# A change to a kernel

A Trainium2 kernel in raw Bass. Each change is traced through the code before it is run; then its result is given, and at the end why.

## The inputs

From the reference program:

~~~python
D_MODEL = 2048
BATCH = 1
SEQ = 256
DEPTH = 1
DEC_BATCH = 8
DEC_SEQ = 8
PAST_LEN = 1024
PAGE_SIZE = 128
N_HEADS = 16
HEAD_DIM = 64
KV_HEADS = 4
NSA_WIDTH = N_HEADS * HEAD_DIM
KV_WIDTH = KV_HEADS * HEAD_DIM
ROT_DIM = HEAD_DIM // 4
ROPE_THETA = 500000.0
L_CMP = 32
STRIDE = 16
CMP_R = L_CMP // STRIDE
CMP_HIDDEN = 128
L_SEL = 64
SEL_RATIO = L_SEL // STRIDE
SEL_INNER = (L_SEL - L_CMP) // STRIDE + 1
TOP_N = 16
WINDOW = 512
WIN_QB = 128
SEL_QB = 32
SGU_WIDTH = D_MODEL // 2
SGU_GROUPS = 8
SGU_GROUP_DIM = SGU_WIDTH // SGU_GROUPS
CHUNK = 128
MIX_WIDTH = NSA_WIDTH + SGU_WIDTH
IN_COLS = NSA_WIDTH + 6 * KV_WIDTH + 3 * N_HEADS + 2 * SGU_WIDTH
N_MEM = 256
MEM_HEADS = 4
MEM_HEAD_DIM = 128
MEM_WIDTH = MEM_HEADS * MEM_HEAD_DIM
N_GROUPS = 4
EXPERTS_PER_GROUP = 4
N_EXPERTS = N_GROUPS * EXPERTS_PER_GROUP
TOP_K_IN_GROUP = 2
EXPERT_FF = 512
EPS = 1e-6
NEG_INF = -1e30
BIG = 1e9
kernel_name = 'nsa_gmlp_hybrid_step'
~~~

The reference program's inputs, by name, type and shape:

~~~text
x_prompt: float32 [1, 256, 2048]
x_sample: float32 [8, 8, 2048]
cache_cmp_k: float32 [1, 80, 128, 4, 64]
cache_cmp_v: float32 [1, 80, 128, 4, 64]
cache_sel_k: float32 [1, 80, 128, 4, 64]
cache_sel_v: float32 [1, 80, 128, 4, 64]
cache_win_k: float32 [1, 8, 512, 4, 64]
cache_win_v: float32 [1, 8, 512, 4, 64]
cache_mem_k: float32 [1, 8, 256, 4, 128]
cache_mem_v: float32 [1, 8, 256, 4, 128]
page_table: int32 [8, 8]
mem_prompt: float32 [1, 256, 2048]
w_in: float32 [1, 2048, 4656]
g_attn_norm: float32 [1, 2048]
pe_cmp_k: float32 [1, 32, 64]
w_cmp_k1: float32 [1, 2048, 128]
w_cmp_k2: float32 [1, 128, 64]
pe_cmp_v: float32 [1, 32, 64]
w_cmp_v1: float32 [1, 2048, 128]
w_cmp_v2: float32 [1, 128, 64]
g_sgu_v: float32 [1, 1024]
w_sgu: float32 [1, 8, 128, 128]
b_sgu: float32 [1, 8, 128]
g_nsa_out: float32 [1, 1024]
g_sgu_out: float32 [1, 1024]
w_out: float32 [1, 2048, 2048]
g_mem_norm: float32 [1, 2048]
g_mem_src: float32 [1, 2048]
w_mem_q: float32 [1, 2048, 512]
w_mem_k: float32 [1, 2048, 512]
w_mem_v: float32 [1, 2048, 512]
w_mem_o: float32 [1, 512, 2048]
g_moe_norm: float32 [1, 2048]
w_router_group: float32 [1, 2048, 4]
w_router_expert: float32 [1, 2048, 16]
w_exp_gate: float32 [1, 16, 2048, 512]
w_exp_up: float32 [1, 16, 2048, 512]
w_exp_down: float32 [1, 16, 512, 2048]
g_final: float32 [2048]
~~~

## The kernel

This version passes the check below. Parts that the changes do not touch are left out, as marked.

~~~python
from contextlib import ExitStack, contextmanager
import concourse.bass as bass
import numpy as np
from concourse import mybir
F32 = mybir.dt.float32
I32 = mybir.dt.int32
ALU = mybir.AluOpType
ACT = mybir.ActivationFunctionType
AX = mybir.AxisListType.X
D = 2048
P = 128
KC = D // P
SEQ = 256
NB = 8
NT = 8
NS = NB * NT
PAST = 1024
PAGE = 128
NPG = PAST // PAGE
NH = 16
HD = 64
NG = 4
NJ = NH // NG
KVW = NG * HD
ROT = 16
STRIDE = 16
CH = 128
NSUB = PAST // STRIDE
NCS = NSUB - 1
NSUBP = SEQ // STRIDE
NCP = NSUBP - 1
# ... lines 32 to 36 left out
SG = 8
IN_COLS = 4656
NMEM = 256
MH = 4
# ... lines 41 to 53 left out
TOK = SEQ + NS
# ... lines 55 to 58 left out
    rows = np.zeros((TILES, P))
    rows[0], rows[1] = p, P + p
    rows[2] = PAST + p % NT
# ... lines 62 to 89 left out
        "first": np.tile(4.0 - np.arange(4), (P, 1)),
        "tile_over": np.tile(np.array([-1.0, NS, 2 * NS, 3 * NS, 4 * NS]), (P, 1)),
        "before": np.tile((np.arange(NE)[None, :] < np.arange(NE)[:, None]).reshape(1, -1) * 1.0, (P, 1)),
# ... lines 93 to 102 left out
    at, off = {}, 0
    for k, v in parts.items():
        v = v.reshape(P, -1)
        at[k] = (off, v.shape[1])
        off += v.shape[1]
    return np.concatenate([v.reshape(P, -1) for v in parts.values()], 1).astype(np.float32), at
class Steps:
    def __init__(self, sem):
        self.sem, self.n, self.turn, self.eng = sem, 0, 0, None
    def on(self, eng):
        self.eng = eng
        return self
    def link(self, ins):
        self.n += 1
        ins.then_inc(self.sem, 1)
        self.eng.wait_ge(self.sem, self.turn + self.n)
    @contextmanager
    def loop(self, i, turns, per):
        start, self.turn = self.n, i * per
        yield
        assert self.n - start == per, self.n - start
        self.n, self.turn = start + turns * per, 0
def trunk(nc, A, out, scratch, const_at):
    top = ExitStack()
    with top:
        def sb(scope, name, shape, dt=F32):
            return scope.enter_context(nc.sbuf_tensor(name, shape, dt))
        kept_sems, phase_sems = [], []
        def sem(name, keep=False):
            handle = nc.alloc_semaphore(name=name)
            (kept_sems if keep else phase_sems).append(handle)
            return handle
# ... lines 135 to 139 left out
        bank = [bank2[i // 2][:, 512 * (i % 2):512 * (i % 2) + 512] for i in range(8)]
# ... lines 141 to 148 left out
        ident = cst("ident")
# ... lines 150 to 170 left out
        right = lambda name, shape: w1_scope.enter_context(nc.sbuf_tensor(name, shape, F32, side="right"))
        w1 = right("w1", [P, 2, KC, CH])
        pe_rows, peT, pe_bias = right("pe_rows", [KC, 2, P]), right("peT", [P, 2, KC]), right("pe_bias", [P, 2])
        w2k, w2v = right("w2k", [P, P]), right("w2v", [P, HD])
# ... lines 175 to 181 left out
        with ExitStack() as scope:
# ... lines 183 to 196 left out
            NORMS = [(mem_x[:, r, :], P, mem_loaded[r], gain_src, hmT[:, :, r * P:(r + 1) * P], hn[:, r, :]) for r in range(2)] \
# ... lines 198 to 200 left out
            with nc.Block() as block:
# ... lines 202 to 224 left out
                def _(act):
                    for k, (src, rows, loaded, _, _, to) in enumerate(NORMS):
# ... lines 227 to 229 left out
                        act.activation(to, src, ACT.Square, accum_out=ms[0:rows, k:k + 1]).then_inc(squared, 1)
                        act.wait_ge(scaled, k + 1)
                        act.activation(ms[0:rows, k:k + 1], ms[0:rows, k:k + 1], ACT.Sqrt).then_inc(rooted, 1)
                    for k in range(4):
                        act.wait_ge(mem_made, k + 1)
                        act.copy(mem_kv[:, k % 2, MW * (k // 2):MW * (k // 2) + MW], bank[4 * (k // 2) + k % 2]).then_inc(mem_kept, 1)
                @block.vector
                def _(dve):
                    own = dve_steps.on(dve)
                    def normalise(k):
                        src, rows, _, _, _, to = NORMS[k]
                        v = ms[0:rows, k:k + 1]
                        dve.wait_ge(squared, k + 1)
                        dve.tensor_scalar(v, v, 1.0 / D, EPS, ALU.mult, ALU.add).then_inc(scaled, 1)
                        dve.wait_ge(rooted, k + 1)
                        own.link(dve.reciprocal(v, v))
                        dve.tensor_scalar(to, src, v, None, ALU.mult).then_inc(normed, 1)
# ... lines 247 to 302 left out
        qT = sb(attn, "qT", [P, 8, TOK])
        qrT = sb(attn, "qrT", [P, 8, TOK])
        kT = sb(attn, "kT", [P, 4, TOK])
        with ExitStack() as scope:
# ... lines 307 to 335 left out
            def copy_jobs(eng, copy, v, n):
                for k, (_, rows, dst) in enumerate(JOBS.get(n, ()), J_BEFORE[n]):
                    if k % 2 == v:
                        eng.wait_ge(turned, k + 1)
                        copy(dst, bank[3 + 4 * v][:, :].rearrange("p (c r) -> p c r", c=4)[:, :, 0:rows]).then_inc(copied[v], 1)
            with nc.Block() as block:
                @block.sync
                def _(sp):
# ... lines 344 to 370 left out
                    for n in range(2, NT_IN):
                        load(n)
                        done = n - 2
                        if done in (KS, KW, KC_):
                            sp.wait_ge(taken_a, done + 1)
                            sp.wait_ge(taken_d, done + 1)
                            if done != KC_:
                                sp.wait_ge(roped, done + 1)
# ... lines 379 to 389 left out
                        if n == V1:
                            for u, kind in enumerate("kv"):
                                sp.dma_start(w1[:, u, :, :], A[f"w_cmp_{kind}1"][0].rearrange("(m p) h -> p m h", p=P)).then_inc(cw_loaded, 16)
                                sp.dma_start(pe_rows[:, u, :], A[f"pe_cmp_{kind}"][0].rearrange("(m l) d -> m (l d)", m=KC)).then_inc(cw_loaded, 16)
                            for h in range(2):
                                sp.dma_start(w2k[:, HD * h:HD * h + HD], A["w_cmp_k2"][0]).then_inc(cw_loaded, 16)
# ... lines 396 to 409 left out
                def _(pe):
# ... lines 411 to 441 left out
                    def pe_terms():
                        pe.wait_ge(cw_loaded, 16 * 7)
                        for u in range(2):
                            mm = pe.transpose(bank[3][:, 16 * u:16 * u + KC], pe_rows[:, u, :], ident[0:KC, 0:KC])
                        mm.then_inc(pe_turned, 1)
                    def pe_sums():
                        pe.wait_ge(pe_copied, 1)
                        for u in range(2):
                            for m in range(KC):
                                mm = pe.matmul(bank[7][0:1, P * u:P * u + P], peT[:, u, m:m + 1], w1[:, u, m, :], start=(m == 0), stop=(m == KC - 1))
# ... lines 452 to 466 left out
                def _(act):
# ... lines 468 to 473 left out
                    def take(n):
                        u, (a, width) = n % 2, COLS[n]
                        z, half = a - Q_COLS, width // 2
                        for r in (0, 2) if n in (KS, KW, KC_) else range(TILES):
# ... lines 478 to 487 left out
                            for to, of in pieces:
                                ins = act.activation(to, of, ACT.Gelu_apprx_tanh) if n > KC_ and n != GU else act.copy(to, of)
                        ins.then_inc(taken_a, 1)
                    for n in range(NT_IN):
# ... lines 492 to 505 left out
                        copy_jobs(act, act.copy, 0, n)
                @block.vector
                def _(dve):
                    own = dve_steps.on(dve)
                    cos2 = cst("cos2", to="p (r n) -> p r n", r=TILES)
                    sin2 = cst("sin2", to="p (r n) -> p r n", r=TILES)
                    def rope(x, r, heads):
                        a, b = (t[:, 0:heads * ROT].rearrange("p (h d) -> p h d", d=ROT) for t in (ta, tb))
                        over = lambda v, k: v.unsqueeze(1).to_broadcast([P, heads, k])
# ... lines 515 to 517 left out
                        own.link(dve.tensor_tensor(x, a, b, ALU.add))
                    def take(n):
                        u, (a, width) = n % 2, COLS[n]
                        z = a - Q_COLS
                        if n in (Q0, Q1):
# ... lines 523 to 527 left out
                            for r in range(TILES):
                                rope(QR[:, r, :].rearrange("p (h d) -> p h d", d=HD)[:, :, 0:ROT], r, 2 * NJ)
                        else:
# ... lines 531 to 536 left out
                            for r in range(TILES):
                                rope(Z[:, r, z:z + KVW].rearrange("p (h d) -> p h d", d=HD)[:, :, 0:ROT], r, NG)
# ... lines 539 to 545 left out
                    dve.tensor_scalar(vms[:, :], vms[:, :], 1.0 / SW, EPS, ALU.mult, ALU.add).then_inc(v_scaled, 1)
# ... lines 547 to 551 left out
                        dve.scalar_tensor_tensor(out=v, in0=v, scalar=vms[:, r:r + 1], in1=vgain[:, :],
                                                 op0=ALU.mult, op1=ALU.mult).then_inc(v_ready, 1)
                    dve.wait_ge(pe_turned, 1)
                    dve.tensor_copy(peT[:, :, :], bank[3][:, 0:32].rearrange("p (u m) -> p u m", u=2)).then_inc(pe_copied, 1)
                    dve.wait_ge(pe_summed, 1)
                    for u, row in enumerate((ta, tb)):
                        ins = dve.tensor_copy(row[0:1, :], bank[7][0:1, P * u:P * u + P])
                    ins.then_inc(pe_kept, 1)
                    dve.wait_ge(pe_made, 1)
                    dve.tensor_copy(pe_bias[:, :], bank[3][:, 64:66])
            def bank_view(n):
                return lambda b: b[:, 0:n * P].rearrange("p (c r) -> p c r", c=n)
        in_scope.close()
        end_of_era()
        kcT = sb(attn, "kcT", [P, 2, NB * NCS])
        kcT_p = sb(attn, "kcT_p", [P, 2, NCP])
        vc = sb(attn, "vc", [NCS, NB, KVW])
        vc_p = sb(attn, "vc_p", [NCP, KVW])
        pages = sb(attn, "pages", [1, NB * NPG], I32)
        gates_ht = sb(attn, "gates_ht", [P, NB, 3])
        qr_bd = sb(attn, "qr_bd", [P, 2, NB, P])
        q_bd = sb(attn, "q_bd", [P, 2, NB, P])
        first_pages = []
        def ids_of(sp, b):
# ... lines 576 to 595 stand in the diff
                    sp.dma_start(pages[:, :], A["page_table"].rearrange("b n -> (b n)").unsqueeze(0)).then_inc(pages_loaded, 16)
                    sp.wait_ge(gates_stored, 16)
                    for h in range(NH):
                        sp.dma_start(gates_ht[h * NT:(h + 1) * NT, :, :],
                                     scratch["gates"][:, 3 * h:3 * h + 3].rearrange("(b t) c -> t b c", b=NB)).then_inc(gates_loaded, 16)
                    for u in range(2):
                        src = out[("cmp_k_p", "cmp_v_p")[u]][0, 0].rearrange("(n s) g d -> n (s g d)", s=STRIDE)
                        for v in range(2):
                            sp.wait_ge(regrouped[v], NB + u - 1)
                        sp.dma_start(raw[0:NSUBP, u, :], src).then_inc(prompt_loaded[u], 16)
                    sp.wait_ge(gates_loaded, 16 * NH)
                    sp.wait_ge(pages_loaded, 16)
# ... lines 608 to 613 stand in the diff
                        for v in range(2):
                            pool.wait_ge(regrouped[v], turn - 1)
# ... lines 616 to 664 stand in the diff
                    if turn < NB:
                        eng.wait_ge(raw_loaded[u], turn // 2 * 16 + 16)
                    else:
                        eng.wait_ge(prompt_loaded[u], 16)
                    if turn:
                        eng.wait_ge(sub_turned, (turn - 1) * 8 + 4 * v + 4)
# ... lines 671 to 713 stand in the diff
                        dve.wait_ge(kv_made, turn + 1)
                        if turn % 2 == 0:
# ... lines 716 to 722 stand in the diff
                            ins = dve.tensor_copy(vc_p[:, :], bank[7][0:NCP, 0:KVW])
                        else:
# ... lines 725 to 742 stand in the diff
        raw_scope.close()
        cmp_pT = sb(attn, "cmp_pT", [NCS, NB, P])
        drop_add = sb(attn, "drop_add", [P, NB, NBLK])
        o_s = sb(attn, "o_s", [P, NB, HD])
        with ExitStack() as scope:
            sc = sb(scope, "cmp_s", [P, NB, NCS])
            pc = sb(scope, "cmp_p", [P, NB, NCS])
            pg = sb(scope, "cmp_pg", [P, NB, NCS])
            st = sb(scope, "cmp_stat", [P, 4, NB])
            ps = sb(scope, "cmp_ps", [P, 3, NB, NBLK - 2])
            cmp_scored, cmp_centred, cmp_exp, cmp_prob, cmp_grouped, cmp_turned, cmp_gated = (
                sem("c_" + x) for x in ("scored", "centred", "exp", "prob", "grouped", "turned", "gated"))
            k_in = sb(scope, "k_in", [P, 12, KVW])
            v_in = sb(scope, "v_in", [P, 2, 12, KVW])
            keyT = sb(scope, "keyT", [P, 2, 12 * P])
            q_now = sb(scope, "q_now", [P, 2, P])
            vc_now = sb(scope, "vc_now", [NCS, KVW])
            s = sb(scope, "s", [P, 2, PAST + NS + WIN + NS])
            S_W = PAST + NS
            s_neg = sb(scope, "s_neg", [P, 2])
            s_new = sb(scope, "s_new", [P, 2])
            s_sum = sb(scope, "s_sum", [P, 2])
            pT = sb(scope, "pT", [P, 15, P])
            k_loaded = [sem(f"s_k_loaded{m}") for m in range(3)]
# ... lines 767 to 774 left out
            def samples(eng, body, own=None, per=0):
                with eng.Fori(0, NB // 2 - 1) as i:
# ... lines 777 to 781 left out
            with nc.Block() as block:
                @block.sync
                def _(sp):
# ... lines 785 to 791 left out
                    def load_values(b, ids):
                        to, done = v_in[:, b % 2], v_loaded[b % 2]
                        if b >= 2:
                            sp.wait_ge(o_made[b % 2], b // 2)
                        for j in range(NPG):
                            sp.dma_start(to[:, j, :], A["cache_sel_v"][0, bass.ds(ids[j], 1)].rearrange("o p g d -> (o p) (g d)")).then_inc(done, 16)
                        sp.dma_start(to[:, NPG:12, :], A["cache_win_v"][0, b].rearrange("(n p) g d -> p n (g d)", p=P)).then_inc(done, 16)
# ... lines 799 to 814 left out
                def _(pe):
                    def turn_keys(b):
                        for n, (c, m) in enumerate(KBLOCKS):
# ... lines 818 to 821 left out
                            for k in range(4):
                                mm = pe.transpose(bank[4 + n % 2][:, k * P:k * P + P], k_in[:, 4 * m + k, c * P:c * P + P], ident)
                            mm.then_inc(k_turned[n % 2], 1)
                    def scores(b):
# ... lines 826 to 832 left out
                        for n in range(3):
                            for g in range(NG):
                                half, rows = slice(HD * (g % 2), HD * (g % 2) + HD), slice(32 * g, 32 * g + 32)
# ... lines 836 to 839 left out
                        for n in range(2):
                            for g in range(NG):
                                half, rows = slice(HD * (g % 2), HD * (g % 2) + HD), slice(32 * g, 32 * g + 32)
# ... lines 843 to 845 left out
                    for b in range(NB):
                        for g in range(NG):
                            half, rows = slice(HD * (g % 2), HD * (g % 2) + HD), slice(32 * g, 32 * g + 32)
                            mm = pe.matmul(bank[6][rows, NCS * b:NCS * b + NCS], q_bd[half, g // 2, b, rows], kcT[half, g // 2, NCS * b:NCS * b + NCS],
# ... lines 850 to 854 left out
                    pe.matmul(bank[7][:, 0:NB * NCS], cst("group"), pc[:, :, :].rearrange("p b n -> p (b n)"),
# ... lines 856 to 858 left out
                    for b in range(NB):
                        mm = pe.transpose(bank[6 + b // 4][0:NCS, (b % 4) * P:(b % 4) * P + P], sc[:, b, :], ident)
                    mm.then_inc(cmp_turned, 1)
                    def step(b, u, i, left):
                        if left:
                            scores(b + 1)
                        for n, blocks in enumerate(PBLOCKS):
# ... lines 866 to 869 left out
                            for k, (slot, off, width) in enumerate(blocks):
                                mm = pe.transpose(bank[6 + n % 2][0:width, k * P:k * P + P], s[:, u, off:off + width], ident)
# ... lines 872 to 891 left out
                def copy_keys(eng, copy, v, b, part=range(6)):
                    for n, (c, m) in enumerate(KBLOCKS):
                        if n % 2 == v and n in part:
                            eng.wait_ge(k_turned[v], b * 3 + n // 2 + 1)
                            copy(keyT[:, c, 512 * m:512 * m + 512], bank[4 + v]).then_inc(k_copied[v], 1)
                BRANCHES = ((0, S_W), (S_W, S_W + WIN + NS))
                @block.scalar
                def _(act):
# ... lines 900 to 904 left out
                    def values(b):
                        act.copy(vc_now[:, :], vc[:, bass.ds(b, 1), :].rearrange("p o n -> p (o n)")).then_inc(vc_ready, 1)
# ... lines 907 to 912 left out
                    def step(b, u, i, left):
                        for n, blocks in enumerate(PBLOCKS):
# ... lines 915 to 920 left out
                            act.copy(pT[:, slot:slot + z - a, :], bank[6 + n % 2][:, a * P:z * P].rearrange("p (k r) -> p k r", r=P)).then_inc(p_copied, 1)
# ... lines 922 to 932 left out
                def _(dve):
                    own = dve_steps.on(dve)
                    def queries(b):
                        dve.tensor_copy(q_now[:, :, :], qr_bd[:, :, b, :]).then_inc(q_ready, 1)
# ... lines 937 to 959 left out
                    def compressed(b):
                        dve.tensor_copy(pT[0:NCS, 14, :], cmp_pT[:, b, :]).then_inc(cp_ready, 1)
# ... lines 962 to 965 left out
                    dve.tensor_tensor(sc[:, :, :], sc[:, :, :], st[:, 0, :].unsqueeze(2).to_broadcast([P, NB, NCS]), ALU.subtract).then_inc(cmp_centred, 1)
# ... lines 967 to 970 left out
                    dve.tensor_tensor(pc[:, :, :], pc[:, :, :], st[:, 1, :].unsqueeze(2).to_broadcast([P, NB, NCS]), ALU.mult).then_inc(cmp_prob, 1)
                    dve.wait_ge(cmp_prob, 1)
                    dve.tensor_tensor(sc[:, :, :], pc[:, :, :], gates_ht[:, :, 0:1].to_broadcast([P, NB, NCS]), ALU.mult).then_inc(cmp_gated, 1)
# ... lines 974 to 989 left out
                    for n in range(2):
                        dve.tensor_copy(cmp_pT[:, 4 * n:4 * n + 4, :], bank[6 + n][0:NCS, :].rearrange("p (b r) -> p b r", b=4)).then_inc(cp_kept, 1)
# ... lines 992 to 1014 left out
        with ExitStack() as scope:
# ... lines 1016 to 1044 left out
            GATE_BANK = [5, 4, 4, 5, 4, 5]
# ... lines 1046 to 1049 left out
            with nc.Block() as block:
# ... lines 1051 to 1060 left out
                def _(pe):
# ... lines 1062 to 1071 left out
                    def turn(n):
                        r, c, j = STEPS[n]
                        for k, (what, x) in enumerate(GROUPS[n], G_BEFORE[n]):
                            if k >= 2:
                                pe.wait_ge(copied, k - 1)
                            to = bank[6 + k % 2]
# ... lines 1078 to 1116 left out
                    def spread():
# ... lines 1118 to 1122 left out
                        pe.matmul(bank[5][:, n + SG:n + 2 * SG], b_s[:, :], ident[0:SG, 0:SG], start=True, stop=True).then_inc(rep_made, 1)
                    def mix_part(k):
                        to = bank[GATE_BANK[k]]
# ... lines 1126 to 1174 left out
                def _(act):
# ... lines 1176 to 1182 left out
                    def copies(n):
# ... lines 1184 to 1187 left out
                        for k, (what, x) in enumerate(GROUPS[n], G_BEFORE[n]):
                            act.wait_ge(turned, k + 1)
                            if what == "keys":
                                act.copy(pT[:, m % 2, :, :, x, j, :], bank[6 + k % 2].rearrange("p (g k q) -> p g k q", g=2, k=2)).then_inc(copied, 1)
                            else:
                                act.copy(pcT[:, m % 2, x, :], bank[6 + k % 2][0:NCP, :]).then_inc(copied, 1)
                    def keep(m):
                        act.wait_ge(o_made, m + 1)
                        if m >= 2:
                            act.wait_ge(backed, m - 1)
                        act.copy(oT[:, m % 2, :], bank[5]).then_inc(o_kept, 1)
# ... lines 1199 to 1218 left out
                def _(dve):
# ... lines 1220 to 1241 left out
                    def compressed():
                        wide = lambda v: v.unsqueeze(3).to_broadcast([P, 2, 16, NCP])
# ... lines 1244 to 1250 left out
                        dve.tensor_tensor(s_c[:, :, :, :], s_c[:, :, :, :], wide(stat_c[:, 0]), ALU.subtract).then_inc(c_centred, 1)
                    def compressed_weights():
                        wide = lambda v: v.unsqueeze(3).to_broadcast([P, 2, 16, NCP])
# ... lines 1254 to 1264 left out
                        dve.tensor_tensor(s_c[:, :, :, :], s_c[:, :, :, :], wide(stat_c[:, 2]), ALU.mult).then_inc(c_ready, 1)
                    def place(m):
                        r, c, _ = STEPS[4 * m]
                        dve.wait_ge(backed, m + 1)
                        dve.tensor_copy(mix[:, r, 512 * c:512 * c + 512].rearrange("p (g j d) -> p j g d", g=2, j=NJ),
                                        bank[4].rearrange("p (j g d) -> p j g d", j=NJ, g=2)).then_inc(placed, 1)
# ... lines 1271 to 1289 left out
                    def gate_part(k):
                        dve.wait_ge(mixed, k + 1)
                        held = bank[GATE_BANK[k]]
                        for i in range(2 if k < 4 else 4):
                            if k < 4:
                                g = 2 * k + i
                                made, rows, tiles, bias = held[:, 256 * i:256 * i + 256].rearrange("p (r d) -> p r d", r=2), slice(0, P), slice(0, 2), b_rows[:, g:g + 1]
                            else:
                                g = 4 * (k - 4) + i
                                made, rows, tiles, bias = held[0:NS, P * i:P * i + P].unsqueeze(1), slice(0, NS), slice(2, 3), rep[:, SG * NT + g:SG * NT + g + 1]
# ... lines 1300 to 1322 left out
                    dve.tensor_scalar(first_ms[:, :], first_ms[:, :], 1.0 / SW, EPS, ALU.mult, ALU.add).then_inc(first_scaled, 1)
# ... lines 1324 to 1356 left out
        with ExitStack() as scope:
# ... lines 1358 to 1378 left out
            q_bd = flat[:, 5120:6144].rearrange("p (b h r) -> p b h r", b=NB, h=MH)
# ... lines 1380 to 1390 left out
            keys_turned, keys_kept, hq_made, hq_kept, bd_zero, bd_ready, scored, max_ready, exp_ready, p_ready = (sem("m_" + n) for n in (
# ... lines 1392 to 1398 left out
            with nc.Block() as block:
# ... lines 1400 to 1434 left out
                def _(pool):
                    pool.wait_ge(turned, 24)
                    pool.memset(q_bd, 0.0).then_inc(bd_zero, 1)
# ... lines 1438 to 1589 left out
                def _(act):
                    def square(k, to, src, total):
                        if k:
                            act.wait_ge(squared, k)
                        act.activation(to, src, ACT.Square, accum_out=total).then_inc(squared, 1)
# ... lines 1595 to 1609 left out
                    for g in range(16):
                        act.wait_ge(keys_turned, g + 1)
                        act.copy(m_keyT[:, :, g // 2, (g % 2) * P:(g % 2) * P + P], bank[g % 2].rearrange("p (h r) -> p h r", h=MH)).then_inc(keys_kept, 1)
                    act.wait_ge(bd_zero, 1)
                    for h in range(MH):
                        act.wait_ge(hq_kept, h + 1)
                        act.copy(q_bd[:, :, h, NT * h:NT * h + NT], hqT[:, h, SEQ:SEQ + NS].rearrange("p (b t) -> p b t", b=NB)).then_inc(bd_ready, 1)
# ... lines 1617 to 1622 left out
                    def keep_p(n):
                        act.wait_ge(p_turned, 2 * n + 1)
                        act.copy(pT[n][:, 0:4, :], bank[0].rearrange("p (j r) -> p j r", r=P)).then_inc(p_kept_a, 1)
                    def keep_o(r):
                        act.wait_ge(o_made, r + 1)
                        act.copy(o_mT[:, :, r * P:r * P + P], bank[2 + r].rearrange("p (h r) -> p h r", h=MH)).then_inc(o_kept, 1)
# ... lines 1629 to 1643 left out
                    act.copy(o_rows[:, 0, :], bank[0]).then_inc(s_kept_a, 1)
# ... lines 1645 to 1658 left out
                def _(dve):
# ... lines 1660 to 1667 left out
                    def add(to, r, n):
                        cols = x[0:ROWS[r], r, 512 * n:512 * n + 512]
                        if r < 2:
                            dve.tensor_tensor(cols, to, cols, ALU.add).then_inc(added, 1)
                            return
                        dve.tensor_tensor(cols[:, 0:256], to[0:NS, 0:256], cols[:, 0:256], ALU.add)
                        dve.tensor_tensor(cols[:, 256:512], to[64:128, 0:256], cols[:, 256:512], ALU.add).then_inc(added, 1)
                    def stats(v, r):
# ... lines 1676 to 1678 left out
                        dve.tensor_scalar(ms[0:rows, v, r:r + 1], ms[0:rows, v, r:r + 1], 1.0 / D, EPS, ALU.mult, ALU.add).then_inc(scaled, 1)
# ... lines 1680 to 1686 left out
                    for r in range(TILES + 1):
                        if r == 1:
                            drain(MIX, 0)
                        if 1 <= r < TILES:
                            rows = ROWS[r]
                            dve.wait_ge(squared, 2 * r)
                            dve.tensor_scalar(ms_mix[0:rows, r, :], ms_mix[0:rows, r, :], 1.0 / SW, EPS, ALU.mult, ALU.add).then_inc(scaled, 1)
# ... lines 1694 to 1767 left out
        with ExitStack() as scope:
# ... lines 1769 to 1777 left out
            both = sb(scope, "both", [P, TILES, NE])
# ... lines 1779 to 1799 left out
            with nc.Block() as block:
# ... lines 1801 to 1835 left out
                def _(dve):
                    own = dve_steps.on(dve)
                    L = own.link
                    wide = lambda v, k: v.unsqueeze(2).to_broadcast([P, TILES, k])
# ... lines 1840 to 1852 left out
                    dve.tensor_tensor(eg[:, :, :], g, wide(m[:, 0, :], 4), ALU.subtract).then_inc(g_centred, 1)
# ... lines 1854 to 1862 left out
                    dve.tensor_tensor(m[:, 4, :], m[:, 3, :], m[:, 2, :], ALU.subtract).then_inc(e_centred, 1)
# ... lines 1864 to 1869 left out
                    dve.tensor_tensor(both[:, :, :], both[:, :, :], wide(cst("valid"), NE), ALU.mult).then_inc(sel_ready, 1)
# ... lines 1871 to 1882 left out
                    L(dve.tensor_tensor(prior[:, :, :], cst("before", to="p (e f) -> p e f", e=NE),
                                        tiles[:, :].unsqueeze(1).to_broadcast([P, NE, NE]), ALU.mult))
# ... lines 1885 to 1922 left out
        with ExitStack() as scope:
# ... lines 1924 to 1946 left out
            with nc.Block() as block:
# ... lines 1948 to 2045 left out
                def _(act):
                    def step(turn, u, i):
                        act.wait_ge(gu_used[3], turn + 1)
                        act.wait_ge(act_ready, turn)
                        act.activation(gate[UP, :], bank[4 + u][0:NS, :], ACT.Silu).then_inc(silu_ready, 1)
                        act.wait_ge(a_turned, turn + 1)
                        act.copy(actT[:, :, :], bank[6][:, 0:4 * NS].rearrange("p (k r) -> p k r", k=4)).then_inc(a_copied, 1)
                        act.wait_ge(d_used[u][3], i + 1)
                        act.wait_ge(y_stored, turn * 32)
                        act.copy(y[:, u, 0, :], bank[2 * u]).then_inc(y_copied_a, 1)
# ... lines 2056 to 2074 left out
        with ExitStack() as scope:
# ... lines 2076 to 2080 left out
            with nc.Block() as block:
# ... lines 2082 to 2090 left out
                def _(dve):
                    own = dve_steps.on(dve)
                    def add(r):
                        rows = P if r < 2 else NS
                        dve.wait_ge(y_loaded[r], 32)
                        own.link(dve.tensor_tensor(x[0:rows, r, :], x[0:rows, r, :], y2[0][0:rows, r, :], ALU.add))
                        dve.tensor_tensor(x[0:rows, r, :], x[0:rows, r, :], y2[1][0:rows, r, :], ALU.add).then_inc(summed, 1)
                    def finish(k):
                        r = ORDER[k]
                        dve.wait_ge(squared, k + 1)
                        dve.tensor_scalar(ms[:, r:r + 1], ms[:, r:r + 1], 1.0 / D, EPS, ALU.mult, ALU.add).then_inc(scaled, 1)
# ... lines 2102 to 2145 left out
~~~

## The check

Each version is built for the chip and then run in the instruction-level simulator with its race detector on. The run must end, and the outputs must be finite and agree with the reference within bounds. A version can fail by a data race, a semaphore race, a deadlock, NaN or inf, wrong values, a read of memory that it has not written, or a refusal by the build. The simulator fills memory that was never written with NaN and refuses most reads of bytes that still belong to an earlier tile.

## Change 1, to the kernel above

~~~diff
--- before.py
+++ after.py
@@ -576,20 +576,27 @@
             return [sp.value_load(pages[0:1, b * NPG + j:b * NPG + j + 1], min_val=0, max_val=A["cache_sel_k"].shape[1] - 1)
                     for j in range(NPG)]
         with ExitStack() as scope:
+            LEAD = 3
             rawg = sb(scope, "rawg", [P, 2, STRIDE * KVW // 2])
-            subT = sb(scope, "subT", [P, 8, 512])
+            x_odd = sb(scope, "x_odd", [P, LEAD, 2 * NG * NSUB // 2])
+            d_even = sb(scope, "d_even", [P, LEAD, 2 * NG * NSUB // 2])
+            d_odd = sb(scope, "d_odd", [P, LEAD, 2 * NG * (NSUB // 2 - 1)])
+            w_both = sb(scope, "w_both", [P, 2, KC // 2, CH])
             hid = sb(scope, "hid", [P, 504])
-            pages_loaded, gates_loaded, bd_zero = (sem(x) for x in ("pages_loaded", "gates_loaded", "bd_zero"))
+            pages_loaded, gates_loaded, bd_zero, w_summed = (sem(x) for x in ("pages_loaded", "gates_loaded", "bd_zero", "w_summed"))
+            prompt_loaded = [sem(f"prompt_loaded{u}") for u in range(2)]
             regrouped = [sem(f"regrouped{v}") for v in range(2)]
-            prompt_loaded = [sem(f"prompt_loaded{u}") for u in range(2)]
-            sub_turned = sem("sub_turned")
-            sub_copied = [sem(f"sub_copied{v}") for v in range(2)]
-            hid_summed, hid_ready, kv_made, kv_kept = (sem(x) for x in ("hid_summed", "hid_ready", "kv_made", "kv_kept"))
+            sub_turned, diffs_made, odds_kept = (sem(x) for x in ("sub_turned", "diffs_made", "odds_kept"))
+            hid_summed, hid_added, hid_ready, kv_made, kv_kept = (sem(x) for x in ("hid_summed", "hid_added", "hid_ready", "kv_made", "kv_kept"))
             TURNS = NB + 2
+            HALF, ODD = NSUB // 2, NSUB // 2 - 1
             def rows_of(turn):
                 return NSUBP if turn >= NB else P
             def heads_of(turn):
                 return (NG, NCP) if turn >= NB else (2 * NG, NCS)
+            def hid_banks(turn):
+                u = turn % 2
+                return bank[4 + u][:, 0:8 * HALF], bank[4 + u][:, 8 * HALF:8 * HALF + 8 * ODD], bank[6][:, 256 * u:256 * u + 8 * HALF]
             with nc.Block() as block:
                 @block.sync
                 def _(sp):
@@ -608,6 +615,8 @@
                     first_pages.extend(ids_of(sp, 0))
                 @block.gpsimd
                 def _(pool):
+                    for u in range(2):
+                        pool.tensor_tensor(w_both[:, u, :, :], w1[:, u, 0:8, :], w1[:, u, 8:16, :], ALU.add).then_inc(w_summed, 1)
                     pool.memset(q_bd[:, :, :, :], 0.0)
                     pool.memset(qr_bd[:, :, :, :], 0.0).then_inc(bd_zero, 1)
                     for turn in range(2, NB):
@@ -616,49 +625,61 @@
                         gather_cmp(pool, turn)
                 @block.tensor
                 def _(pe):
-                    def turn_block(turn, q):
+                    def turn_block(k):
+                        turn, q = k // 8, k % 8
                         n = rows_of(turn)
                         if q % 4 == 0:
                             pe.wait_ge(regrouped[q // 4], turn + 1)
-                        if turn * 4 + q // 2 > 1:
-                            pe.wait_ge(sub_copied[q % 2], turn * 4 + q // 2 - 1)
+                        if k >= 4:
+                            pe.wait_ge(diffs_made, k - 3)
+                            pe.wait_ge(odds_kept, k - 3)
                         for g in range(NG):
                             a = g * 512 + (q % 4) * P
-                            mm = pe.transpose(bank[q % 4][:, g * n:g * n + n], rawg[0:n, q // 4, a:a + P], ident[0:n, 0:n])
+                            mm = pe.transpose(bank[k % 4][:, g * n:g * n + n], rawg[0:n, q // 4, a:a + P], ident[0:n, 0:n])
                         mm.then_inc(sub_turned, 1)
-                    def hidden(turn, q):
-                        n, u = rows_of(turn), turn % 2
+                    def hidden(k):
+                        turn, q, to = k // 8, k % 8, k % LEAD
+                        u = turn % 2
                         heads, nk = heads_of(turn)
-                        pe.wait_ge(sub_copied[q % 2], turn * 4 + q // 2 + 1)
-                        if q == 0 and turn >= 2:
-                            pe.wait_ge(hid_ready, turn - 1)
-                        x = subT[:, q, 0:4 * n].rearrange("p (k n) -> p k n", k=heads)
-                        for r in range(2):
-                            mm = pe.matmul(bank[4 + u][:, 0:heads * nk], w1[:, u, 8 * r + q, :], x[:, :, r:r + nk],
-                                           start=(q == 0 and r == 0), stop=(q == 7 and r == 1))
+                        pe.wait_ge(diffs_made, k + 1)
+                        pe.wait_ge(odds_kept, k + 1)
+                        if q == 0:
+                            if turn < 2:
+                                pe.wait_ge(w_summed, turn + 1)
+                            else:
+                                pe.wait_ge(hid_added, turn - 1)
+                        if turn < NB:
+                            even, odd, shared = hid_banks(turn)
+                            pe.matmul(even, w1[:, u, q, :], d_even[:, to, :], start=(q == 0), stop=(q == 7))
+                            pe.matmul(shared, w_both[:, u, q, :], x_odd[:, to, :], start=(q == 0), stop=(q == 7))
+                            mm = pe.matmul(odd, w1[:, u, 8 + q, :], d_odd[:, to, :], start=(q == 0), stop=(q == 7))
+                        else:
+                            x = d_even[:, to, 0:heads * NSUBP].rearrange("p (k n) -> p k n", k=heads)
+                            for r in range(2):
+                                mm = pe.matmul(bank[4 + u][:, 0:heads * nk], w1[:, u, 8 * r + q, :], x[:, :, r:r + nk],
+                                               start=(q == 0 and r == 0), stop=(q == 7 and r == 1))
                         if q == 7:
                             mm.then_inc(hid_summed, 1)
                     def keys_values(turn):
                         heads, nk = heads_of(turn)
                         pe.wait_ge(hid_ready, turn + 1)
-                        if turn >= 2:
-                            pe.wait_ge(kv_kept, turn - 1)
+                        if turn:
+                            pe.wait_ge(kv_kept, turn)
                         if turn % 2 == 0:
-                            mm = pe.matmul(bank[6][:, 0:heads * nk], w2k[:, :], hid[:, 0:heads * nk], start=True, stop=True)
+                            mm = pe.matmul(bank[7][:, 0:heads * nk], w2k[:, :], hid[:, 0:heads * nk], start=True, stop=True)
                         else:
                             for k in range(heads):
                                 mm = pe.matmul(bank[7][0:nk, HD * k:HD * k + HD], hid[:, nk * k:nk * k + nk], w2v[:, :],
                                                start=True, stop=True)
                         mm.then_inc(kv_made, 1)
-                    for q in range(8):
-                        turn_block(0, q)
-                    for turn in range(TURNS):
-                        for q in range(8):
-                            hidden(turn, q)
-                            if turn + 1 < TURNS:
-                                turn_block(turn + 1, q)
-                            if q == 1 and turn:
-                                keys_values(turn - 1)
+                    for k in range(LEAD):
+                        turn_block(k)
+                    for k in range(TURNS * 8):
+                        hidden(k)
+                        if k % 8 == 5 and k >= 8:
+                            keys_values(k // 8 - 1)
+                        if k + LEAD < TURNS * 8:
+                            turn_block(k + LEAD)
                     keys_values(TURNS - 1)
                 def regroup(eng, copy, v, turn):
                     n, u = rows_of(turn), turn % 2
@@ -671,43 +692,61 @@
                     half = raw[0:n, u, v * 2048:v * 2048 + 2048]
                     copy(rawg[0:n, v, :].rearrange("p (g s d) -> p g s d", g=NG, d=HD),
                          half.rearrange("p (s g d) -> p g s d", g=NG, d=HD)).then_inc(regrouped[v], 1)
-                def copy_block(eng, copy, turn, q):
-                    wide = 4 * rows_of(turn)
-                    eng.wait_ge(sub_turned, turn * 8 + q + 1)
-                    copy(subT[:, q, 0:wide], bank[q % 4][:, 0:wide]).then_inc(sub_copied[q % 2], 1)
                 @block.scalar
                 def _(act):
+                    def odds(k):
+                        act.wait_ge(sub_turned, k + 1)
+                        if k < 8 * NB:
+                            x = bank[k % 4].rearrange("p (k m y) -> p k m y", m=HALF, y=2)
+                            act.copy(x_odd[:, k % LEAD, :].rearrange("p (k m) -> p k m", m=HALF), x[:, :, :, 1]).then_inc(odds_kept, 1)
+                        else:
+                            act.copy(d_even[:, k % LEAD, 32:64], bank[k % 4][:, 32:64]).then_inc(odds_kept, 1)
+                    def activate(turn):
+                        heads, nk = heads_of(turn)
+                        act.wait_ge(hid_added, turn + 1)
+                        act.activation(hid[:, 0:heads * nk], hid[:, 0:heads * nk], ACT.Silu,
+                                       bias=pe_bias[:, turn % 2:turn % 2 + 1]).then_inc(hid_ready, 1)
                     regroup(act, act.copy, 0, 0)
-                    for turn in range(TURNS + 1):
-                        for q in (0, 2):
-                            if turn < TURNS:
-                                copy_block(act, act.copy, turn, q)
-                        if turn + 1 < TURNS:
-                            regroup(act, act.copy, 0, turn + 1)
-                        for q in (4, 6):
-                            if turn < TURNS:
-                                copy_block(act, act.copy, turn, q)
-                        if not turn:
-                            continue
-                        done = turn - 1
-                        heads, nk = heads_of(done)
-                        act.wait_ge(hid_summed, done + 1)
-                        if done:
-                            act.wait_ge(kv_made, done)
-                        act.activation(hid[:, 0:heads * nk], bank[4 + done % 2][:, 0:heads * nk], ACT.Silu,
-                                       bias=pe_bias[:, done % 2:done % 2 + 1]).then_inc(hid_ready, 1)
+                    for turn in range(TURNS):
+                        for q in range(8):
+                            odds(8 * turn + q)
+                            if q == 3 and turn:
+                                activate(turn - 1)
+                            if q == 4 and turn + 1 < TURNS:
+                                regroup(act, act.copy, 0, turn + 1)
+                    activate(TURNS - 1)
                 @block.vector
                 def _(dve):
-                    regroup(dve, dve.tensor_copy, 1, 0)
-                    def blocks():
+                    def block_part(n):
+                        src, dst = ((qT, q_bd), (qrT, qr_bd))[n // 4]
+                        c, h = n // 2 % 2, n % 2
+                        rows, a = slice(64 * h, 64 * h + 64), (2 * c + h) * 32
                         dve.wait_ge(bd_zero, 1)
-                        for src, dst in ((qT, q_bd), (qrT, qr_bd)):
-                            for c in range(2):
-                                for h in range(2):
-                                    rows = slice(64 * h, 64 * h + 64)
-                                    a = (2 * c + h) * 32
-                                    dve.tensor_copy(dst[rows, c, :, a:a + 32].rearrange("p b (j t) -> p j b t", j=NJ),
-                                                    src[rows, 4 * c:4 * c + 4, 256:256 + NS].rearrange("p j (b t) -> p j b t", b=NB))
+                        dve.tensor_copy(dst[rows, c, :, a:a + 32].rearrange("p b (j t) -> p j b t", j=NJ),
+                                        src[rows, 4 * c:4 * c + 4, 256:256 + NS].rearrange("p j (b t) -> p j b t", b=NB))
+                    def diffs(k):
+                        dve.wait_ge(sub_turned, k + 1)
+                        if k < 8 * NB:
+                            x = bank[k % 4].rearrange("p (k n) -> p k n", n=NSUB)
+                            dve.tensor_tensor(d_even[:, k % LEAD, :].rearrange("p (k m) -> p k m", m=HALF),
+                                              x[:, :, 0:NSUB:2], x[:, :, 1:NSUB:2], ALU.subtract)
+                            dve.tensor_tensor(d_odd[:, k % LEAD, :].rearrange("p (k m) -> p k m", m=ODD),
+                                              x[:, :, 1:NSUB - 2:2], x[:, :, 2:NSUB:2], ALU.subtract).then_inc(diffs_made, 1)
+                        else:
+                            dve.tensor_copy(d_even[:, k % LEAD, 0:32], bank[k % 4][:, 0:32]).then_inc(diffs_made, 1)
+                    def add(turn):
+                        dve.wait_ge(hid_summed, turn + 1)
+                        if turn:
+                            dve.wait_ge(kv_made, turn)
+                        if turn >= NB:
+                            dve.tensor_copy(hid[:, 0:NG * NCP], bank[4 + turn % 2][:, 0:NG * NCP]).then_inc(hid_added, 1)
+                            return
+                        even, odd, shared = hid_banks(turn)
+                        shared = shared.rearrange("p (k m) -> p k m", m=HALF)
+                        to = hid[:, 0:8 * NCS].rearrange("p (k n) -> p k n", n=NCS)
+                        dve.tensor_tensor(to[:, :, 0:NCS:2], even.rearrange("p (k m) -> p k m", m=HALF), shared, ALU.add)
+                        dve.tensor_tensor(to[:, :, 1:NCS:2], shared[:, :, 0:ODD], odd.rearrange("p (k m) -> p k m", m=ODD),
+                                          ALU.subtract).then_inc(hid_added, 1)
                     def keep(turn):
                         i = turn // 2
                         prompt = turn >= NB
@@ -716,7 +755,7 @@
                             n = NCP if prompt else 2 * NCS
                             for h in range(2):
                                 rows = slice(64 * h, 64 * h + 64)
-                                src = bank[6][rows, 0:NG * n].rearrange("p (c g n) -> p c g n", c=2, g=2)[:, :, h, :]
+                                src = bank[7][rows, 0:NG * n].rearrange("p (c g n) -> p c g n", c=2, g=2)[:, :, h, :]
                                 dst = kcT_p[rows, :, :] if prompt else kcT[rows, :, i * n:i * n + n]
                                 ins = dve.tensor_copy(dst, src)
                         elif prompt:
@@ -725,18 +764,20 @@
                             ins = dve.tensor_copy(vc[:, 2 * i:2 * i + 2, :].rearrange("p b (g d) -> p g b d", g=NG),
                                                   bank[7][0:NCS, :].rearrange("p (g b d) -> p g b d", g=NG, b=2))
                         ins.then_inc(kv_kept, 1)
+                    regroup(dve, dve.tensor_copy, 1, 0)
                     for turn in range(TURNS):
-                        for q in (1, 3):
-                            copy_block(dve, dve.tensor_copy, turn, q)
-                        if turn >= 2:
-                            keep(turn - 2)
-                        for q in (5, 7):
-                            copy_block(dve, dve.tensor_copy, turn, q)
-                        if turn + 1 < TURNS:
-                            regroup(dve, dve.tensor_copy, 1, turn + 1)
-                        if turn == 2:
-                            blocks()
+                        for q in range(8):
+                            diffs(8 * turn + q)
+                            if q == 0 and turn >= 2:
+                                keep(turn - 2)
+                            if q == 2 and turn:
+                                add(turn - 1)
+                            if q >= 3 and q < 7 and turn in (2, 3):
+                                block_part(4 * (turn - 2) + q - 3)
+                            if q == 7 and turn + 1 < TURNS:
+                                regroup(dve, dve.tensor_copy, 1, turn + 1)
                     keep(TURNS - 2)
+                    add(TURNS - 1)
                     keep(TURNS - 1)
         end_of_era()
         w1_scope.close()
~~~

### Trace

1. The diff in order.
- Allocations: `subT` goes; `x_odd`, `d_even`, `d_odd` (three slots each) and `w_both` come. `w_summed`, `diffs_made`, `odds_kept`, `hid_added` replace `sub_copied`. `hid_banks` places even and odd in bank 4+u and shared in bank 6.
- GpSimd: two adds of `w1` halves into `w_both`.
- PE: `turn_block(k)` on bank k%4, `hidden(k)`, `keys_values` now always on bank 7, and a lead of 3 blocks.
- ScalarE: `odds`, and `activate` in place on `hid`.
- VectorE: `block_part`, `diffs`, `add`, `keep` reading bank 7, and a new loop order.

2. Sizes. NSUB=64, HALF=32, ODD=31, NCS=63. `x_odd` and `d_even` hold 3·256·4 = 3072 bytes each, `d_odd` 3·248·4 = 2976, `w_both` 2·8·128·4 = 8192: 17312 bytes against 16384 for `subT`. Growth is 928 bytes. The total cannot be formed from the printed lines.

3. Algebra. Even output m needs W0·x[2m] + W1·x[2m+1], which equals W0·(x[2m]−x[2m+1]) + (W0+W1)·x[2m+1]. Odd needs W0·x[2m+1] + W1·x[2m+2], which equals shared − W1·(x[2m+1]−x[2m+2]). The slices `1:NSUB - 2:2` and `2:NSUB:2` give 31 each. Even fills 0,2,..,62 of `hid` and odd fills 1,..,61. The intended mathematics is right.

4. Slot reuse. Does `odds(3)` overwrite slot 0 before `hidden(0)` has read it? It waits `sub_turned` 4, incremented by `turn_block(3)`, which PE issues after `hidden(0)`. Matmuls complete in program order, so the reader is done. `diffs(3)` has the same wait. For k=79, slot 1, `turn_block(79)` follows `hidden(76)`. Closed for all three buffers.

5. Transpose banks. `turn_block(4)` writes bank 0 after `diffs_made` 1 and `odds_kept` 1, so both readers of block 0 are done. At k=79 the waits are 76, covering block 75 in bank 3. Closed against PE.

6. Progress. In turn T, `turn_block(8T+8)` follows `hidden(8T+5)` and needs `regrouped[0]` T+2; ScalarE does that at q=4, after `odds(8T+4)`. `turn_block(8T+12)` follows `hidden(8T+9)` and needs `regrouped[1]` T+2, made at q=7. `keys_values(T-1)` after `hidden(8T+5)` needs `hid_ready` T; `add` at q=2 and `activate` at q=3 supply it, and neither needs a later PE block. It also needs `kv_kept` T-1, from `keep(T-2)` at q=0. At the end, `add(9)` needs `kv_made` 9, issued at k=77; `keep(8)` precedes it, then `activate(9)`, `keys_values(9)`, `keep(9)`. No cycle.

7. `hid` reuse. `add(T)` waits `kv_made` T, so `keys_values(T-1)` has finished reading; `activate` waits `hid_added`, and `keys_values` waits `hid_ready`. `w_both` is written on GpSimd, SBUF to SBUF, and `hidden(0)` and `hidden(8)` wait `w_summed` 1 and 2. These are ordered.

8. Accumulation in bank 4+u. Can even and odd stay open together? At k=0, even starts with `start=(q == 0)` and sets bits on columns 0–255. The odd matmul, also `start` at q=0, targets the same bank, columns 256–503. The Trainium skill's page "PSUM — Partial Sum Buffer" says a first matmul clears the written-bits of the whole 2 KiB bank on the quadrants it touches. At k=1 the even matmul has no start and finds clear bits, so it overwrites. The q=0 term of every even output for turns 0 to 7 is lost. That is a certain numerical fault.

9. Operands of the VectorE instructions. `diffs` takes `x[:, :, 0:NSUB:2]` and `x[:, :, 1:NSUB:2]`, both from bank k%4; `add` takes `even` and `shared`, both PSUM. The same skill page allows one tensor input from PSUM, and says a second one reads as zeros with no error reported. On that rule the differences would be wrong as well. The Trainium skill does not say that the build refuses it, so a refusal remains a possibility only.

10. Bank 6 between PE and VectorE. Does anything order `add(T-1)` against turn T's shared matmuls? Take T=1. `add(0)` waits `hid_summed` 1, then reads bank 6, columns 0–255. `hidden(8)` and `hidden(9)` write bank 6, columns 256–511. Their waits are `diffs_made` 9 and 10, `odds_kept`, and `w_summed` 2. For turn 1, `pe.wait_ge(hid_added, turn - 1)` is not even taken. `hidden(10)` waits `diffs_made` 11, incremented by `diffs(10)`, the instruction just before `add(0)` on VectorE. Only `hidden(11)`, waiting `diffs_made` 12, lies behind `add(0)`. So the shared matmul of `hidden(10)` becomes ready just as `add(0)` does, with no wait between them.

11. A middle trip, T=5. `hidden(40)` waits `hid_added` 4, which is `add(3)`, not `add(4)`. `hidden(42)` again writes bank 6, columns 256–511, while `add(4)` reads columns 0–255 on the same 128 partitions. At T=8 `hidden` writes only bank 4, so that trip has no such pair. Turns 1 to 7 all have it.

12. Disjoint columns do not close it: the PSUM page says a TensorE write and a VectorE read on one bank × quadrant collide even at different addresses. The old code kept successive turns in banks 4 and 5, and alternated 6 and 7 for keys and values; the new shared region puts two turns in one bank.

13. Transpose bank readers. `odds(k)` and `diffs(k)` both wait `sub_turned` k+1 and read bank k%4; nothing orders ScalarE against VectorE. The same page counts reads against reads as a collision. The removed `copy_block` split even and odd q, so each bank had one reader. This is a second unordered pair, from k=0 on.

14. Bank 7. `keys_values(T)` waits `kv_kept` T, so `keep(T-1)` has read it; the bank is safe.

15. Weighing. Step 8 gives certain wrong values and step 9 supports them. The unordered same-bank accesses of steps 10 to 13 occur during the run, from block 0 or turn 1, and the check counts a PSUM bank conflict as a data race. The forecast is a race report first, with wrong values as the close alternative and a refusal of the two-PSUM operands behind it.

Verdict before the run: it fails with a data race (chance of passing: 6 in 100).

### Result

The version was refused by the build.

~~~text
AssertionError: tensor_tensor: in0 and in1 cannot both be in PSUM; an instruction reads at most one non-scalar input from PSUM (copy one to SBUF first)
  line 2184, in kernel: trunk(nc, args, out, scratch, const_at)
  line 718, in trunk: @block.vector
  line 770, in _: diffs(8 * turn + q)
  line 731, in diffs: dve.tensor_tensor(d_even[:, k % LEAD, :].rearrange("p (k m) -> p k m", m=HALF),
~~~

## Trying a fix

Step 9 found this: both inputs of the line 731 `tensor_tensor` in `diffs` lie in PSUM; `add` repeats it. One input must come from SBUF: `x_odd` and a staged `shared` serve. Steps 8, 10 and 13 need separate banks and ordering waits.

~~~diff
--- before.py
+++ after.py
@@ -584,5 +584,5 @@
             w_both = sb(scope, "w_both", [P, 2, KC // 2, CH])
             hid = sb(scope, "hid", [P, 504])
-            pages_loaded, gates_loaded, bd_zero, w_summed = (sem(x) for x in ("pages_loaded", "gates_loaded", "bd_zero", "w_summed"))
+            pages_loaded, gates_loaded, bd_zero, w_summed, shared_kept = (sem(x) for x in ("pages_loaded", "gates_loaded", "bd_zero", "w_summed", "shared_kept"))
             prompt_loaded = [sem(f"prompt_loaded{u}") for u in range(2)]
             regrouped = [sem(f"regrouped{v}") for v in range(2)]
@@ -596,6 +596,5 @@
                 return (NG, NCP) if turn >= NB else (2 * NG, NCS)
             def hid_banks(turn):
-                u = turn % 2
-                return bank[4 + u][:, 0:8 * HALF], bank[4 + u][:, 8 * HALF:8 * HALF + 8 * ODD], bank[6][:, 256 * u:256 * u + 8 * HALF]
+                return bank[4][:, 0:8 * HALF], bank[5][:, 0:8 * ODD], bank[6][:, 0:8 * HALF]
             with nc.Block() as block:
                 @block.sync
@@ -647,6 +646,6 @@
                             if turn < 2:
                                 pe.wait_ge(w_summed, turn + 1)
-                            else:
-                                pe.wait_ge(hid_added, turn - 1)
+                            if turn:
+                                pe.wait_ge(hid_added, turn)
                         if turn < NB:
                             even, odd, shared = hid_banks(turn)
@@ -727,10 +726,12 @@
                     def diffs(k):
                         dve.wait_ge(sub_turned, k + 1)
+                        dve.wait_ge(odds_kept, k + 1)
                         if k < 8 * NB:
                             x = bank[k % 4].rearrange("p (k n) -> p k n", n=NSUB)
+                            xo = x_odd[:, k % LEAD, :].rearrange("p (k m) -> p k m", m=HALF)
                             dve.tensor_tensor(d_even[:, k % LEAD, :].rearrange("p (k m) -> p k m", m=HALF),
-                                              x[:, :, 0:NSUB:2], x[:, :, 1:NSUB:2], ALU.subtract)
+                                              x[:, :, 0:NSUB:2], xo, ALU.subtract)
                             dve.tensor_tensor(d_odd[:, k % LEAD, :].rearrange("p (k m) -> p k m", m=ODD),
-                                              x[:, :, 1:NSUB - 2:2], x[:, :, 2:NSUB:2], ALU.subtract).then_inc(diffs_made, 1)
+                                              xo[:, :, 0:ODD], x[:, :, 2:NSUB:2], ALU.subtract).then_inc(diffs_made, 1)
                         else:
                             dve.tensor_copy(d_even[:, k % LEAD, 0:32], bank[k % 4][:, 0:32]).then_inc(diffs_made, 1)
@@ -745,7 +746,11 @@
                         shared = shared.rearrange("p (k m) -> p k m", m=HALF)
                         to = hid[:, 0:8 * NCS].rearrange("p (k n) -> p k n", n=NCS)
-                        dve.tensor_tensor(to[:, :, 0:NCS:2], even.rearrange("p (k m) -> p k m", m=HALF), shared, ALU.add)
-                        dve.tensor_tensor(to[:, :, 1:NCS:2], shared[:, :, 0:ODD], odd.rearrange("p (k m) -> p k m", m=ODD),
-                                          ALU.subtract).then_inc(hid_added, 1)
+                        held = to[:, :, 0:NCS:2]
+                        dve.tensor_copy(held, shared).then_inc(shared_kept, 1)
+                        dve.wait_ge(shared_kept, 2 * turn + 1)
+                        dve.tensor_tensor(to[:, :, 1:NCS:2], held[:, :, 0:ODD], odd.rearrange("p (k m) -> p k m", m=ODD),
+                                          ALU.subtract).then_inc(shared_kept, 1)
+                        dve.wait_ge(shared_kept, 2 * turn + 2)
+                        dve.tensor_tensor(held, even.rearrange("p (k m) -> p k m", m=HALF), held, ALU.add).then_inc(hid_added, 1)
                     def keep(turn):
                         i = turn // 2
~~~

Each `tensor_tensor` now has one PSUM input. `odds_kept` separates the two bank readers; banks 4, 5 and 6 each hold one group; `hidden(8T)` waits for `add(T-1)`. That add needs blocks only through 8T+2, already turned, so no cycle appears. No SBUF is added, one semaphore is. Remaining risks are rounding of the differences against the bounds and same-engine ordering between the two instructions of `diffs`; both look small. Chance of passing: 82 in 100.

The patched version passed the check.

The run confirms that the build accepts the operands and the outputs agree; the patched version was not run on a chip. It cures the refusal. The bank and wait hunks were not tested alone. "Steps 8, 10 and 13 need separate banks" is too strong: by the PSUM page's rule, running even and odd as one accumulation group, with `start` only on its first even matmul and `stop` only on its last odd matmul, also answers step 8. Given up: the alternation of banks 4 and 5 between the turns below `NB`, so `hidden(8T)` now waits for `add(T-1)`.

## Why change 1 failed

A VectorE instruction reads at most one tensor input from PSUM: the PSUM page gives the limit, and the builder enforces it. The `d_odd` subtraction and both instructions of `add` broke it too. Before the change, `copy_block` and the activation on `bank[4 + done % 2]` each had a single tensor input, so neither could break it.

On a chip. The build refuses this version, so no program exists and nothing reaches a chip.

The trace in hindsight. Step 9 named the deciding operands and the one-input limit, then left a refusal as "a possibility only", and step 15 ranked it last. Step 15 also says that the check counts a PSUM bank conflict as a data race, which the printed check does not say. An operand rule that every `diffs` call with `k < 8 * NB` breaks is met as the instruction is built, ahead of anything that needs a run, so a refusal belonged above a race.

Steps 8 and 10 to 13 rest on the PSUM page, but no run tested them alone. The patched version has none of these faults. For step 8, the even, odd and shared groups have banks 4, 5 and 6. For steps 10 to 12, `hidden(8T)` waits for `hid_added` T. For step 13, `diffs` waits for `odds_kept`, so the two readers of a transpose bank are ordered.

To carry over. When a change gives a VectorE instruction two tensor inputs, trace each input to its memory. Two tensor inputs of one instruction in PSUM, pointer scalars not counted, break an operand rule that the builder enforces, so rank that ahead of races or wrong values that need a run.
